# A change to a kernel

A Trainium2 kernel in Tile for eight cores. Each change is traced through the code before it is run; then its result is given, and at the end why.

## The inputs

From the reference program:

~~~python
D_MODEL = 2048
BATCH = 1
SEQ = 256
DEPTH = 1
ATT_WIDTH = D_MODEL // 2
ATT_HEAD_DIM = 64
ATT_HEADS = ATT_WIDTH // ATT_HEAD_DIM
ATT_KV_HEADS = 4
ATT_KV_WIDTH = ATT_KV_HEADS * ATT_HEAD_DIM
WINDOW = 128
ATT_BLOCK = 128
ML_WIDTH = D_MODEL // 2
ML_HEADS = 4
ML_HEAD_DIM = ML_WIDTH // ML_HEADS
ML_CHUNK = 64
CONV_WIDTH = 4
F_BIAS_LO = 3.0
F_BIAS_HI = 6.0
N_BRANCHES = 2
PEER_HEADS = 8
N_KEYS = 128
N_EXPERTS = N_KEYS * N_KEYS
PEER_KEY_DIM = 128
PEER_TOPK_HALF = 16
PEER_TOPK = 16
PEER_TOKEN_BLOCK = 128
EPS = 1e-6
NEG_INF = -1e30
IN_SIZES = (ATT_WIDTH, ATT_KV_WIDTH, ATT_KV_WIDTH,
            ML_WIDTH, ML_WIDTH, ML_WIDTH, ML_WIDTH, ML_HEADS, ML_HEADS,
            N_BRANCHES * D_MODEL)
IN_WIDTH = sum(IN_SIZES)
F_OFFSET = ATT_WIDTH + 2 * ATT_KV_WIDTH + 4 * ML_WIDTH + ML_HEADS
kernel_name = "hybrid_swa_mlstm_peer_block"
_drawn_inputs = setup_float32
def setup_float32(seed: int = 0) -> dict:
    key = jax.random.key(0)
    ks = jax.random.split(key, 20)
    f32 = jnp.float32
    def nrm(k, shape, scale):
        return jax.random.normal(k, shape, f32) * scale
    Dp = DEPTH
    b_in = nrm(ks[3], (Dp, IN_WIDTH), 0.02)
    b_in = b_in.at[:, F_OFFSET:F_OFFSET + ML_HEADS].add(jnp.linspace(F_BIAS_LO, F_BIAS_HI, ML_HEADS))
    return {
        "x": nrm(ks[0], (BATCH, SEQ, D_MODEL), 1.0),
        "norm_mix_g": 1.0 + nrm(ks[1], (Dp, D_MODEL), 0.02),
        "w_in": nrm(ks[2], (Dp, D_MODEL, IN_WIDTH), D_MODEL ** -0.5),
        "b_in": b_in,
        "conv_w": nrm(ks[4], (Dp, CONV_WIDTH, 2 * ML_WIDTH), CONV_WIDTH ** -0.5),
        "conv_b": nrm(ks[5], (Dp, 2 * ML_WIDTH), 0.02),
        "q_norm_g": 1.0 + nrm(ks[6], (Dp, ATT_HEAD_DIM), 0.02),
        "k_norm_g": 1.0 + nrm(ks[7], (Dp, ATT_HEAD_DIM), 0.02),
        "sinks": nrm(ks[8], (Dp, ATT_HEADS), 0.5),
        "ml_norm_g": 1.0 + nrm(ks[9], (Dp, ML_WIDTH), 0.02),
        "w_proj_att": nrm(ks[10], (Dp, ATT_WIDTH, D_MODEL), ATT_WIDTH ** -0.5),
        "w_proj_ml": nrm(ks[11], (Dp, ML_WIDTH, D_MODEL), ML_WIDTH ** -0.5),
        "w_out": nrm(ks[12], (Dp, D_MODEL, D_MODEL), D_MODEL ** -0.5),
        "norm_ffn_g": 1.0 + nrm(ks[13], (Dp, D_MODEL), 0.02),
        "w_peer_q": nrm(ks[14], (Dp, D_MODEL, PEER_HEADS * 2 * PEER_KEY_DIM), D_MODEL ** -0.5),
        "peer_keys": nrm(ks[15], (Dp, PEER_HEADS, 2, N_KEYS, PEER_KEY_DIM), PEER_KEY_DIM ** -0.5),
        "peer_u": nrm(ks[16], (Dp, N_EXPERTS, D_MODEL), D_MODEL ** -0.5),
        "peer_v": nrm(ks[17], (Dp, N_EXPERTS, D_MODEL), PEER_HEADS ** -0.5),
    }
def setup_float32(seed=0):
    import zlib
    import numpy as np
    out = dict(_drawn_inputs(seed))
    spreads = {}
    factors = {'norm_mix_g': 2.693,
     'conv_b': 36.402,
     'q_norm_g': 6.733,
     'k_norm_g': 6.597,
     'sinks': 143.628,
     'ml_norm_g': 15.082,
     'norm_ffn_g': 13.741}
    for name, (base, spread) in spreads.items():
        noise = np.random.default_rng([zlib.crc32(name.encode()), seed]).standard_normal(out[name].shape)
        drawn = base * np.exp(spread * noise) if base else spread * noise
        out[name] = __import__('jax').numpy.asarray(drawn.astype(out[name].dtype))
    for name, factor in factors.items():
        out[name] = (out[name] * factor).astype(out[name].dtype)
    return out
def setup_inputs():
    return {k: jnp.asarray(v).astype(jnp.bfloat16) for k, v in setup_float32(0).items()}
~~~

## The kernel

This version passes the check below. Parts that the changes do not touch are left out, as marked.

~~~python
import numpy as np
import concourse.bass as bass
import concourse.tile as tile
from concourse import mybir
F32 = mybir.dt.float32
F16 = mybir.dt.float16
BF = mybir.dt.bfloat16
U32 = mybir.dt.uint32
A = mybir.AluOpType
ACT = mybir.ActivationFunctionType
AX = mybir.AxisListType
EIGHT = ("core_a", "core_b", "hbm")
GROUPS = [list(range(8))]
EPS = 1e-6
# ... lines 15 to 28 left out
def kernel(tc: tile.TileContext, ins: dict, outs: list) -> None:
    nc = tc.nc
    V, S, G, T, D = nc.vector, nc.scalar, nc.gpsimd, nc.tensor, nc.sync
# ... lines 32 to 34 left out
    b_in = ins["b_in"]
    pid = D.partition_id()
    head = pid // 2
    S_pid = S.partition_id()
    S_head = S_pid // 2
# ... lines 40 to 48 left out
    ET = mybir.EngineType
# ... lines 50 to 54 left out
    ):
        def sb(shape, dt, name, tag=None):
            return kp.tile(shape, dt, name=name, tag=tag or name)
        def bank(name):
            return pm.tile([128, 512], F32, name=name, tag="bank")
        identb = sb([128, 128], BF, "identb")
        identh = sb([128, 128], F16, "identh")
        identf = sb([128, 128], F32, "identf")
# ... lines 63 to 68 left out
        G.affine_select(out=trif[:, 0:128], in_=trif[:, 0:128], pattern=[[1, 128]], compare_op=A.is_ge,
                        fill=0.0, base=0, channel_multiplier=-1)
        mbig = sb([128, 256], F32, "mbig")
        G.memset(mbig[:], 0.0)
        G.affine_select(out=mbig[:, 0:128], in_=mbig[:, 0:128], pattern=[[1, 128]], compare_op=A.is_ge,
                        fill=1e30, base=0, channel_multiplier=-1)
        mattn = sb([128, 2, 256], BF, "mattn")
        G.memset(mattn[:], 0.0)
        for h in range(2):
            G.affine_select(out=mattn[:, h, 0:128], in_=mattn[:, h, 0:128], pattern=[[1, 128]],
                            compare_op=A.is_gt, fill=NEG, base=0, channel_multiplier=-1)
            G.affine_select(out=mattn[:, h, 128:256], in_=mattn[:, h, 128:256], pattern=[[-1, 128]],
                            compare_op=A.is_ge, fill=NEG, base=0, channel_multiplier=1)
        onesh = sb([128, 128], F16, "onesh")
        G.memset(onesh[:], 1.0)
        onesb = sb([128, 128], BF, "onesb")
        G.memset(onesb[:], 1.0)
        onesf = sb([128, 128], F32, "onesf")
        G.memset(onesf[:], 1.0)
        iota2 = sb([128, 128, 2], F16, "iota2")
        G.iota(iota2[:], pattern=[[1, 128], [0, 2]], base=0, channel_multiplier=0,
               allow_small_or_imprecise_dtypes=True)
        iota16 = sb([128, 16], F16, "iota16")
        G.iota(iota16[:], pattern=[[1, 16]], base=0, channel_multiplier=0,
               allow_small_or_imprecise_dtypes=True)
        phalf = sb([128, 8], F32, "phalf")
        G.memset(phalf[:], -0.5)
        uT = [sb([128, 16, 128], BF, f"uT{e}") for e in range(16)]
        xownT = sb([128, 2, 256], BF, "xownT")
        sbc = sb([128, 256], F32, "sbc")
        scol = sb([128, 2], F32, "scol")
        r1 = sb([128, 2], F32, "r1")
        x2 = sb([128, 2, 256], F32, "x2")
        x2hi = sb([128, 2, 256], BF, "x2hi")
        x2lo = sb([128, 2, 256], BF, "x2lo")
        keysT = sb([128, 2, 128], BF, "keysT")
        li2 = sb([128, 16, 2], F16, "li2")
        pcol = sb([128, 48], F32, "pcol")
        wq_p = sb([128, 16, 256], BF, "wq_p", "wq_Am")
        yall = sb([128, 8, 516], F16, "yall", "y_WA")
        early = tc.sbuf_pool(name="early", bufs=1)
        ep = early.__enter__()
        def se(shape, dt, name, tag=None):
            return ep.tile(shape, dt, name=name, tag=tag or name)
        def after(inst, gate):
            if gate is not None:
                tc.add_manual_dep(inst.ins, gate.ins.name,
                                  mybir.DependencyInfo(mybir.DependencyClass.Sync, mybir.DependencyReason.DATA),
                                  reason="paced load")
        def wload(dst, c0, n):
            return D.dma_start(out=dst, in_=w_in[:, bass.ds(c0, n)].rearrange("(k p) c -> p k c", p=128))
        def u_load(e, gate=None):
            after(D.dma_start(out=uT[e][:].rearrange("p k f -> p (k f)"),
# ... lines 122 to 128 stand in the diff
                    V.tensor_copy(uT[e][:, 0:8, :], ps[:])
                else:
                    S.copy(uT[e][:, 8:16, :], ps[:])
        ms = tc.manual_schedule(engines={ET.PE, ET.Activation, ET.SP})
        ms.__enter__()
# ... lines 134 to 175 stand in the diff
        D.dma_start(out=gqk[:, 1, :], in_=ins["k_norm_g"][0:1, :].partition_broadcast(128))
        snk_b = se([128, 2], BF, "snk_b")
        D.dma_start(out=snk_b[:], in_=ins["sinks"][0:1, :].partition_broadcast(128))
        tab = se([128, 26], F32, "tab")
        D.dma_start(out=tab[:], in_=tab_d[bass.ds(pid, 1), :].partition_broadcast(128))
        sel = tab[:, 0:8]
# ... lines 182 to 200 stand in the diff
                c0 = (m // 2) * 8 + (m % 2) * 4 + i
# ... lines 202 to 220 stand in the diff
        def qk_proj(m):
            w = wmq if m < 2 else wmk
            ps = bank("qkps")
            for k in range(16):
                T.matmul(ps[:, 0:256], lhsT=w[:, k, (m % 2) * 128:(m % 2 + 1) * 128], rhs=xT[:, k, :],
                         start=k == 0, stop=k == 15)
            S.activation(xpre[:, m, 3:259], ps[:, 0:256], ACT.Identity, bias=pcol[:, 20 + m:21 + m])
        def qk_conv(m):
            pc = bank("cvps")
            for i in range(4):
                T.matmul(pc[:, 0:256], lhsT=diag[:, m * 4 + i, :], rhs=xpre[:, m, i:i + 256], start=i == 0, stop=i == 3)
            S.activation(qkT[:, m, :], pc[:, 0:256], ACT.Silu, bias=pcol[:, 16 + m:17 + m])
# ... lines 233 to 239 left out
        wg0 = se([128, 16, 256], BF, "wg0", "w_a")
        wg1 = se([128, 16, 256], BF, "wg1", "w_b")
        qd = se([128, 2, 128], F16, "qd")
        kd = se([128, 2, 2, 128], F16, "kd")
        G.memset(kd[:], 0.0)
# ... lines 245 to 254 left out
        V.tensor_scalar(out=gqs[:], in0=gqk[:, 0, :], scalar1=0.125, scalar2=None, op0=A.mult)
# ... lines 256 to 258 left out
        def att_proj(t):
            ps = bank("atps")
            T.matmul(ps[:, 0:264], lhsT=onesb[:], rhs=brow[:, 0:264], start=True, stop=False)
            for k in range(16):
                T.matmul(ps[:, 0:264], lhsT=xT[:, k, t * 128:(t + 1) * 128], rhs=wat[:, k, :], start=False, stop=k == 15)
            V.tensor_tensor(out=ift[:, t, :], in0=ps[:, 256:264], in1=sel, op=A.mult)
            V.tensor_reduce(out=iff[:, t, :], in_=ift[:, t, :].rearrange("p (a b) -> p a b", b=4), axis=AX.X, op=A.add)
            S.activation(sq3[:, t, :], ps[:, 0:192], ACT.Square, scale=0.125)
            V.tensor_reduce(out=ss3[:, t, :], in_=sq3[:, t, :].rearrange("p (h d) -> p h d", d=64), axis=AX.X, op=A.add)
            V.tensor_scalar(out=ss3[:, t, :], in0=ss3[:, t, :], scalar1=EPS, scalar2=None, op0=A.add)
            G.tensor_tensor(out=rr3[:, t, :], in0=ss3[:, t, :], in1=phalf[:, 0:3], op=A.pow)
            S.copy(va[:, t, :], ps[:, 192:256])
# ... lines 271 to 276 left out
        def mv_proj(t):
            ps = bank("mvps")
            T.matmul(ps[:, 0:256], lhsT=onesb[:], rhs=brow[:, 264:520], start=True, stop=False)
            for k in range(16):
                T.matmul(ps[:, 0:256], lhsT=xT[:, k, t * 128:(t + 1) * 128], rhs=wmv[:, k, :], start=False, stop=k == 15)
            S.copy(vm[:, t, :], ps[:, 0:256])
        att_proj(0)
        qk_conv(1)
        att_proj(1)
# ... lines 286 to 302 stand in the diff
        wou = se([128, 16, 256], BF, "wou", "w_d")
        D.dma_start(out=wpa, in_=ins["w_proj_att"][0].rearrange("(k p) c -> p k c", p=128))
        D.dma_start(out=wpm, in_=ins["w_proj_ml"][0].rearrange("(k p) c -> p k c", p=128))
        D.dma_start(out=wou[:], in_=ins["w_out"][0].rearrange("(k p) c -> p k c", p=128))
        xown = se([128, 2, 256], BF, "xown")
# ... lines 308 to 315 stand in the diff
        lfb = se([128, 2, 128], F32, "lfb", "t1_lfb")
        nlb = se([128, 2, 128], F32, "nlb", "t1_nlb")
        for t in range(2):
            V.tensor_scalar(out=ibc[:, t, :], in0=onesf[:], scalar1=iff[:, t, 0:1], scalar2=None, op0=A.mult)
            V.tensor_scalar(out=lfb[:, t, :], in0=onesf[:], scalar1=lf[:, t:t + 1], scalar2=None, op0=A.mult)
            V.tensor_scalar(out=nlb[:, t, :], in0=onesf[:], scalar1=lf[:, t:t + 1], scalar2=-1.0, op0=A.mult, op1=A.mult)
        pF = bank("pF")
# ... lines 323 to 326 left out
        T.matmul(pF[:, 256:384], lhsT=ibc[:, 0, :], rhs=identf[:], start=False, stop=False)
        T.matmul(pF[:, 384:512], lhsT=ibc[:, 1, :], rhs=identf[:], start=False, stop=True)
# ... lines 329 to 332 left out
        S.copy(Fb[:], pF[:, 0:256])
        V.tensor_tensor_scan(out=cb[:], data0=ab[:], data1=ab[:], initial=-3e38, op0=A.max, op1=A.max)
        acol = se([128, 2], F32, "acol")
        atmp = se([128, 128], F32, "atmp")
        for t in range(2):
            V.tensor_tensor(out=atmp[:], in0=ab[:, t * 128:(t + 1) * 128], in1=identf[:], op=A.mult)
            V.tensor_reduce(out=acol[:, t:t + 1], in_=atmp[:], axis=AX.X, op=A.add)
        Dm = se([128, 384], F32, "Dm")
# ... lines 341 to 346 stand in the diff
        S.activation(em[:], em[:], ACT.Exp, scale=-1.0)
        qT = se([128, 256], F16, "qT")
        kT = se([128, 2, 256], F16, "kT")
        for t in range(2):
            ps = pt.tile([128, 3, 128], F16, name="qkt", tag="tp")
            T.transpose(ps[:, 0, :], qd[:, t, :], identh[:])
            for h in range(2):
                T.transpose(ps[:, 1 + h, :], kd[:, t, h, :], identh[:])
            V.tensor_copy(qT[:, t * 128:(t + 1) * 128], ps[:, 0, :])
            V.tensor_copy(kT[:, :, t * 128:(t + 1) * 128], ps[:, 1:3, :])
        pS = bank("pS")
# ... lines 358 to 362 left out
        V.scalar_tensor_tensor(out=Sc[:], in0=pS[:, 0:384], scalar=1.0 / 16.0, in1=Dm[:], op0=A.mult, op1=A.mult)
        pn = [se([128, 2, 256], F16, f"pn{t}") for t in range(2)]
        def att_soft(t):
            nk = 128 if t == 0 else 256
            mo = 128 if t == 0 else 0
            ps = bank("sps")
            for h in range(2):
                o_ = ps[:, h * nk:(h + 1) * nk]
                T.matmul(o_, lhsT=identb[:], rhs=mattn[:, h, mo:256], start=True, stop=False)
# ... lines 372 to 381 left out
            for h in range(2):
                S.activation(pe_[:, h, 0:nk], ps[:, h * nk:(h + 1) * nk], ACT.Exp, bias=mx[:, h:h + 1], accum_out=z[:, h:h + 1])
            S.activation(es[:], es[:], ACT.Exp)
            V.tensor_tensor(out=z[:], in0=z[:], in1=es[:], op=A.add)
            V.reciprocal(z[:], z[:])
            for h in range(2):
# ... lines 388 to 400 stand in the diff
            T.matmul(pN[:, h * 256 + 128:(h + 1) * 256], lhsT=vm[:, 1, h * 128:(h + 1) * 128], rhs=Sc[:, 256:384], start=False, stop=True)
        sqn = se([128, 512], BF, "sqn")
        S.activation(sqn[:], pN[:], ACT.Square)
        hn = se([128, 256], F32, "hn", "t1_lfb")
        hn2 = se([128, 256], F32, "hn2", "t1_nlb")
        V.tensor_scalar(out=hn[:], in0=pN[:, 0:256], scalar1=hsel[:, 0:1], scalar2=None, op0=A.mult)
        V.scalar_tensor_tensor(out=hn2[:], in0=pN[:, 256:512], scalar=hsel[:, 1:2], in1=hn[:], op0=A.mult, op1=A.add)
        send1 = se([128, 2, 256], F16, "send1")
        pav = bank("pav")
        def att_out(t):
            nkt = 1 + t
            pT_ps = pt.tile([128, 4, 128], F16, name="pT_ps", tag="tp")
            pT = se([128, 4, 128], F16, f"pT{t}")
            for h in range(2):
                for j in range(nkt):
                    T.transpose(pT_ps[:, h * nkt + j, :], pn[t][:, h, j * 128:(j + 1) * 128], identh[:])
            V.tensor_copy(pT[:, 0:2 * nkt, :], pT_ps[:, 0:2 * nkt, :])
            return pT
        def att_av(t, pT):
            nkt = 1 + t
            for h in range(2):
                for j in range(nkt):
                    T.matmul(pav[h * 64:(h + 1) * 64, t * 128:(t + 1) * 128], lhsT=va[:, j, :], rhs=pT[:, h * nkt + j, :],
# ... lines 424 to 429 stand in the diff
        T.matmul(pD[:, 256:512], lhsT=onesb[:], rhs=sqn[:, 0:256], start=True, stop=False)
        T.matmul(pD[:, 256:512], lhsT=onesb[:], rhs=sqn[:, 256:512], start=False, stop=True)
# ... lines 432 to 434 left out
        V.tensor_tensor(out=dd[:], in0=dd[:], in1=em[:], op=A.max)
        V.scalar_tensor_tensor(out=dd[:], in0=dd[:], scalar=EPS, in1=dd[:], op0=A.mult, op1=A.mult)
        V.scalar_tensor_tensor(out=R[:], in0=pD[:, 256:512], scalar=1.0 / 256.0, in1=dd[:], op0=A.mult, op1=A.add)
        V.tensor_scalar(out=R[:], in0=R[:], scalar1=1e-18, scalar2=1e18, op0=A.max, op1=A.min)
        S.activation(R[:], R[:], ACT.Ln)
        V.scalar_tensor_tensor(out=R[:], in0=R[:], scalar=0.5, in1=so[:], op0=A.mult, op1=A.add)
        S.activation(R[:], R[:], ACT.Exp, scale=-1.0)
        V.scalar_tensor_tensor(out=send1[:, 1, :], in0=hn2[:], scalar=pcol[:, 29:30], in1=R[:], op0=A.mult, op1=A.mult)
        att_av(1, pT1)
        att_av(0, pT0)
        V.tensor_copy(send1[:, 0, :], pav[:, 0:256])
        e1 = se([128, 8, 2, 256], F16, "e1", "x_e1")
# ... lines 447 to 453 stand in the diff
            ps = bank("gps")
# ... lines 455 to 460 stand in the diff
                T.transpose(pxo[:, m * 2 + t, :], xown[:, t, m * 128:(m + 1) * 128], identb[:])
        V.tensor_copy(xownT[:].rearrange("p m (t q) -> p (m t) q", t=2), pxo[:])
        pkT = pt.tile([128, 2, 128], BF, name="pkT", tag="tp")
        for c in range(2):
            T.transpose(pkT[:, c, :], keys[:, c, :], identb[:])
        V.tensor_copy(keysT[:], pkT[:])
        sd = se([128, 2], F32, "sd")
        V.tensor_scalar(out=sd[:], in0=r1[:], scalar1=1.0, scalar2=None, op0=A.add)
        V.reciprocal(sd[:], sd[:])
        V.tensor_tensor(out=scol[:], in0=sd[:], in1=r1[:], op=A.mult)
        psb = bank("psb")
        sdg = se([128, 2, 128], F32, "sdg")
        for t in range(2):
            V.tensor_scalar(out=sdg[:, t, :], in0=identf[:], scalar1=scol[:, t:t + 1], scalar2=None, op0=A.mult)
            T.matmul(psb[:, t * 128:(t + 1) * 128], lhsT=onesf[:], rhs=sdg[:, t, :], start=True, stop=True)
        V.tensor_copy(sbc[:], psb[:, 0:256])
        pA = bank("pA")
        pM = bank("pM")
        gate = None
        for m in range(2):
            for k in range(8):
                g_ = T.matmul(pA[:, m * 256:(m + 1) * 256], lhsT=wpa[:, k, m * 128:(m + 1) * 128], rhs=e1[:, k, 0, :], start=k == 0, stop=k == 7)
# ... lines 483 to 491 stand in the diff
        for m in range(2):
            V.scalar_tensor_tensor(out=mg1[:, m * 256:(m + 1) * 256], in0=gt[:, m, :], scalar=1.0, in1=pA[:, m * 256:(m + 1) * 256],
                                   op0=A.add, op1=A.mult)
            V.scalar_tensor_tensor(out=mg2[:, m * 256:(m + 1) * 256], in0=gt[:, 2 + m, :], scalar=1.0, in1=pM[:, m * 256:(m + 1) * 256],
                                   op0=A.add, op1=A.mult)
            V.tensor_tensor(out=send2[:, m, :], in0=mg1[:, m * 256:(m + 1) * 256], in1=mg2[:, m * 256:(m + 1) * 256], op=A.add)
        e2 = se([128, 8, 2, 256], F16, "e2", "x_e2")
# ... lines 499 to 505 stand in the diff
        for m in range(2):
            for k in range(16):
# ... lines 508 to 518 stand in the diff
        for m in range(2):
            V.scalar_tensor_tensor(out=x2[:, m, :], in0=pO2[:, m * 256:(m + 1) * 256], scalar=0.5, in1=xownT[:, m, :], op0=A.mult, op1=A.add)
# ... lines 521 to 527 stand in the diff
                T.matmul(pq[:, t:t + 1], lhsT=sqz[:, m, t * 128:(t + 1) * 128], rhs=onesh[:, 0:1], start=m == 0, stop=m == 1)
        V.tensor_scalar(out=send3[:, 512:514], in0=pq[:, 0:2], scalar1=1.0 / 256.0, scalar2=None, op0=A.mult)
        V.scalar_tensor_tensor(out=send3[:, 514:516], in0=pq[:, 0:2], scalar=1.0 / 256.0, in1=send3[:, 512:514],
                               op0=A.mult, op1=A.subtract)
        V.tensor_copy(x2hi[:], x2[:])
        V.tensor_tensor(out=x2lo[:], in0=x2[:], in1=x2hi[:], op=A.subtract)
# ... lines 534 to 541 stand in the diff
        lp = late.__enter__()
        bpool = tc.sbuf_pool(name="bpool", bufs=2)
        bp = bpool.__enter__()
        def sl(shape, dt, name, tag=None):
            return lp.tile(shape, dt, name=name, tag=tag or name)
# ... lines 547 to 552 stand in the diff
        ss4 = sl([128, 4], F32, "ss4")
        V.tensor_reduce(out=ss4[:], in_=yall[:, :, 512:516].rearrange("p r t -> p t r"), axis=AX.X, op=A.add)
        V.tensor_tensor(out=ss2[:], in0=ss4[:, 0:2], in1=ss4[:, 2:4], op=A.add)
# ... lines 556 to 595 stand in the diff
        tif = sl([128, 4, 16], F16, "tif")
        cand = sl([128, 2, 256], F32, "cand")
        cand2 = sl([128, 2, 256], F32, "cand2")
        cv = sl([128, 2, 16], F32, "cv")
        cp = sl([128, 2, 16], U32, "cp")
        pau = sl([128, 2, 2, 16], U32, "pau")
        paf = sl([128, 2, 2, 16], F16, "paf")
        pk = sl([128, 2, 3, 16], F16, "pk")
        eq = sl([128, 16, 16], F16, "eq")
# ... lines 605 to 610 stand in the diff
                V.max(tv[:, a, 0:8], sc[:, a, :])
                V.max_index(ti[:, a, 0:8], tv[:, a, 0:8], sc[:, a, :])
                V.match_replace(sc2[:, a, :], tv[:, a, 0:8], sc[:, a, :], -3e38)
                V.max(tv[:, a, 8:16], sc2[:, a, :])
                V.max_index(ti[:, a, 8:16], tv[:, a, 8:16], sc2[:, a, :])
            V.tensor_copy(tif[:, 2 * t:2 * t + 2, :], ti[:, 2 * t:2 * t + 2, :])
            V.tensor_tensor(out=cand[:, t, :].rearrange("p (a b) -> p a b", b=16),
                            in0=tv[:, 2 * t, :].unsqueeze(2).to_broadcast([128, 16, 16]),
                            in1=tv[:, 2 * t + 1, :].unsqueeze(1).to_broadcast([128, 16, 16]), op=A.add)
            V.max(cv[:, t, 0:8], cand[:, t, :])
            V.max_index(cp[:, t, 0:8], cv[:, t, 0:8], cand[:, t, :])
# ... lines 622 to 630 stand in the diff
            for c in range(2):
                V.tensor_tensor(out=eq[:], in0=paf[:, t, c, :].unsqueeze(2).to_broadcast([128, 16, 16]),
                                in1=iota16[:].unsqueeze(1).to_broadcast([128, 16, 16]), op=A.is_equal)
# ... lines 634 to 639 stand in the diff
            ppk = pt.tile([16, 3, 128], F16, name="ppk", tag="tp")
# ... lines 641 to 651 stand in the diff
            a_ = Am[:, t * 64:(t + 1) * 64, :, :]
# ... lines 653 to 658 left out
        def w_piece(q):
            t, qq = q // 4, q % 4
            if qq == 0:
                am_build(t)
                Wt[t] = sb([128, 16, 128], F16, f"Wt{t}", f"uT{t}")
            Bm = bp.tile([128, 16, 128, 2], F16, name="Bm", tag="Bm")
            V.tensor_tensor(out=Bm[:], in0=iota2[:].unsqueeze(1).to_broadcast([128, 16, 128, 2]),
                            in1=ijg[t][:, 1, qq * 32:(qq + 1) * 32].rearrange("p (a b) -> p a b", b=2).unsqueeze(2).to_broadcast([128, 16, 128, 2]),
                            op=A.is_equal)
            pw = pu.tile([128, 512], F32, name="pw", tag="up")
            for tt in range(32):
                T.matmul(pw[:, tt * 16:(tt + 1) * 16], lhsT=Bm[:, tt // 2, :, tt % 2], rhs=Am[:, q * 16 + tt // 2, :, tt % 2],
                         start=True, stop=True)
# ... lines 672 to 705 stand in the diff
        fin = [sl([128, 256], BF, f"fin{t}") for t in range(2)]
        fall = [sb([128, 8, 256], BF, f"fall{t}", f"uT{8 + t}") for t in range(2)]
        def down(t, d4):
            ps = bank("ops")
            for j in range(4):
                d = d4 * 4 + j
                for i in range(16):
                    T.matmul(ps[:, j * 128:(j + 1) * 128], lhsT=vt[:, i, d * 128:(d + 1) * 128], rhs=WA[t][:, i, :],
                             start=i == 0, stop=i == 15)
            V.tensor_copy(oT[t][:, d4 * 4:d4 * 4 + 2, :].rearrange("p a f -> p (a f)"), ps[:, 0:256])
            S.copy(oT[t][:, d4 * 4 + 2:d4 * 4 + 4, :].rearrange("p a f -> p (a f)"), ps[:, 256:512])
# ... lines 717 to 721 left out
        def finish(t):
            ps = bank("fps")
            for m in range(2):
                o_ = ps[:, m * 128:(m + 1) * 128]
                T.matmul(o_, lhsT=x2hi[:, m, t * 128:(t + 1) * 128], rhs=identb[:], start=True, stop=False)
                T.matmul(o_, lhsT=x2lo[:, m, t * 128:(t + 1) * 128], rhs=identb[:], start=False, stop=False)
                for r in range(8):
                    T.matmul(o_, lhsT=oR[t][:, r, m * 128:(m + 1) * 128], rhs=identb[:], start=False, stop=r == 7)
            V.tensor_copy(fin[t][:], ps[:, 0:256])
            with tc.collective(replica_groups=GROUPS, shared_outs=[fall[t][:]], sems=1) as cc:
# ... lines 732 to 749 stand in the diff
        bpool.__exit__(None, None, None)
        late.__exit__(None, None, None)
~~~

## The check

Each version is built for the chip and then run in the instruction-level simulator with its race detector on. The run must end, and the outputs must be finite and agree with the reference within bounds. A version can fail by a data race, a semaphore race, a deadlock, NaN or inf, wrong values, a read of memory that it has not written, or a refusal by the build. The simulator fills memory that was never written with NaN and refuses most reads of bytes that still belong to an earlier tile. Tile gives a tile its slot at its first write; tiles of one tag take their slots in the order in which the code first writes them, while other ready work may be reordered; a deadlock over slots is found when the kernel is built.

## Change 1, to the kernel above

~~~diff
--- before.py
+++ after.py
@@ -122,7 +122,7 @@
                               in_=ins["peer_u"][0, e * 128:(e + 1) * 128, :]), gate)
         def u_flip(e):
             for hf in range(2):
-                ps = pu.tile([128, 8, 128], BF, name="ups", tag="up")
+                ps = (pu if hf == 0 else pm).tile([128, 8, 128], BF, name="ups", tag="up" if hf == 0 else "bank")
                 for k in range(8):
                     T.transpose(ps[:, k, :], uT[e][:, hf * 8 + k, :], identb[:])
                 if hf == 0:
@@ -134,42 +134,43 @@
         xt = se([128, 2, 2048], BF, "xt", "x_e1")
         for t in range(2):
             D.dma_start(out=xt[:, t, :], in_=x[t * 128:(t + 1) * 128, :])
-        prow = se([128, 128], BF, "prow")
-        G.memset(prow[:], 0.0)
+        prow = se([48, 128], BF, "prow")
+        cw = ins["conv_w"][0]
+        def bload(q, hd, j, n, c0):
+            q.dma_start(out=prow[j:j + n, :], in_=b_in[0, bass.ds(c0, n * 128)].rearrange("(k p) -> k p", p=128))
         S.dma_start(out=prow[32:48, :], in_=ins["norm_mix_g"][0].rearrange("(k p) -> k p", p=128))
-        cw = ins["conv_w"][0]
-        for j, base in ((0, 0), (1, 1024)):
-            for m in range(2):
-                S.dma_start(out=prow[j * 8 + m * 4:j * 8 + m * 4 + 4, :], in_=cw[:, bass.ds(base + m * 128 + S_head * 256, 128)])
-        for j, base in ((0, 0), (1, 1024)):
-            S.dma_start(out=prow[16 + 2 * j:18 + 2 * j, :],
-                        in_=ins["conv_b"][0, bass.ds(base + S_head * 256, 256)].rearrange("(k p) -> k p", p=128))
-        def bload(j, n, c0):
-            S.dma_start(out=prow[j:j + n, :], in_=b_in[0, bass.ds(c0, n * 128)].rearrange("(k p) -> k p", p=128))
-        bload(20, 2, 1536 + S_head * 256)
-        bload(22, 2, 2560 + S_head * 256)
-        bload(24, 1, 4608 + S_pid * 128)
-        bload(25, 2, 5640 + S_pid * 256)
-        bload(27, 2, 7688 + S_pid * 256)
-        S.dma_start(out=prow[29:30, :], in_=ins["ml_norm_g"][0:1, :])
-        S.dma_start(out=prow[30:32, :], in_=ins["norm_ffn_g"][0].rearrange("(k p) -> k p", p=128))
+        for m in range(2):
+            S.dma_start(out=prow[8 + m * 4:12 + m * 4, :], in_=cw[:, bass.ds(1024 + m * 128 + S_head * 256, 128)])
+        bload(S, S_head, 22, 2, 2560 + S_head * 256)
+        bload(S, S_head, 20, 2, 1536 + S_head * 256)
+        S.preload_act_table_set("silu_and_others")
         wat = se([128, 16, 264], BF, "wat", "w_d")
         wmk = se([128, 16, 256], BF, "wmk", "w_a")
         wmq = se([128, 16, 256], BF, "wmq", "w_b")
         wmv = se([128, 16, 256], BF, "wmv", "w_c")
         wo = se([128, 16, 128], BF, "wo")
         wload(wmk[:], 2560 + head * 256, 256)
+        for m in range(2):
+            D.dma_start(out=prow[m * 4:4 + m * 4, :], in_=cw[:, bass.ds(m * 128 + head * 256, 128)])
+        for j, base in ((0, 0), (1, 1024)):
+            D.dma_start(out=prow[16 + 2 * j:18 + 2 * j, :],
+                        in_=ins["conv_b"][0, bass.ds(base + head * 256, 256)].rearrange("(k p) -> k p", p=128))
+        bload(D, head, 24, 1, 4608 + pid * 128)
+        bload(D, head, 25, 2, 5640 + pid * 256)
+        bload(D, head, 27, 2, 7688 + pid * 256)
+        D.dma_start(out=prow[29:30, :], in_=ins["ml_norm_g"][0:1, :])
+        D.dma_start(out=prow[30:32, :], in_=ins["norm_ffn_g"][0].rearrange("(k p) -> k p", p=128))
         wload(wmq[:], 1536 + head * 256, 256)
         wload(wat[:, :, 0:128], pid * 128, 128)
+        wload(wat[:, :, 128:192], 1024 + head * 64, 64)
+        wload(wat[:, :, 192:256], 1280 + head * 64, 64)
+        wload(wat[:, :, 256:264], 5632, 8)
         brow = se([128, 520], BF, "brow")
         G.memset(brow[:], 0.0)
         D.dma_start(out=brow[0:1, 256:264], in_=b_in[0:1, 5632:5640])
         D.dma_start(out=brow[0:1, 0:128], in_=b_in[0:1, bass.ds(pid * 128, 128)])
         D.dma_start(out=brow[0:1, 128:192], in_=b_in[0:1, bass.ds(1024 + head * 64, 64)])
         D.dma_start(out=brow[0:1, 192:256], in_=b_in[0:1, bass.ds(1280 + head * 64, 64)])
-        wload(wat[:, :, 128:192], 1024 + head * 64, 64)
-        wload(wat[:, :, 192:256], 1280 + head * 64, 64)
-        wload(wat[:, :, 256:264], 5632, 8)
         D.dma_start(out=brow[0:1, 264:520], in_=b_in[0:1, bass.ds(3584 + head * 256, 256)])
         gqk = se([128, 2, 64], BF, "gqk")
         D.dma_start(out=gqk[:, 0, :], in_=ins["q_norm_g"][0:1, :].partition_broadcast(128))
@@ -182,19 +183,37 @@
         hsel = tab[:, 8:10]
         wload(wmv[:], 3584 + head * 256, 256)
         wload(wo[:], 4608 + pid * 128, 128)
-        for e in range(3):
-            u_load(e)
+        u_load(0)
+        u_load(1)
         xn = se([128, 2, 2048], F16, "xn", "x_e2")
-        ssx = se([128, 2], F32, "ssx")
-        for t in range(2):
-            S.activation(xn[:, t, :], xt[:, t, :], ACT.Square, scale=2048.0 ** -0.5, accum_out=ssx[:, t:t + 1])
-            V.tensor_scalar(out=ssx[:, t:t + 1], in0=ssx[:, t:t + 1], scalar1=EPS, scalar2=None, op0=A.add)
-            G.tensor_tensor(out=r1[:, t:t + 1], in0=ssx[:, t:t + 1], in1=phalf[:, 0:1], op=A.pow)
+        ssx = se([128, 2, 2], F32, "ssx")
+        ssv = se([128, 2], F32, "ssv")
+        for t in range(2):
+            S.activation(xn[:, t, 0:1024], xt[:, t, 0:1024], ACT.Square, scale=2048.0 ** -0.5, accum_out=ssx[:, t, 0:1])
+            V.scalar_tensor_tensor(out=xn[:, t, 1024:2048], in0=xt[:, t, 1024:2048], scalar=1.0 / 2048.0, in1=xt[:, t, 1024:2048],
+                                   op0=A.mult, op1=A.mult, accum_out=ssx[:, t, 1:2])
+            V.scalar_tensor_tensor(out=ssv[:, t:t + 1], in0=ssx[:, t, 0:1], scalar=EPS, in1=ssx[:, t, 1:2], op0=A.add, op1=A.add)
+            G.tensor_tensor(out=r1[:, t:t + 1], in0=ssv[:, t:t + 1], in1=phalf[:, 0:1], op=A.pow)
             V.tensor_scalar(out=xn[:, t, :], in0=xt[:, t, :], scalar1=r1[:, t:t + 1], scalar2=None, op0=A.mult)
         pps = pt.tile([128, 48], BF, name="pps", tag="tp")
-        T.transpose(pps[:], prow[0:48, :], identb[0:48, 0:48])
-        V.tensor_copy(pcol[:], pps[:])
-        gmix = pcol[:, 32:48]
+        xT = se([128, 16, 256], F16, "xT")
+        xps = [pm.tile([128, 4, 256], F16, name="xps", tag="bank") for kq in range(4)]
+        for t in range(2):
+            for kq in range(4):
+                for k4 in range(4):
+                    k = kq * 4 + k4
+                    T.transpose(xps[kq][:, k4, t * 128:(t + 1) * 128], xn[:, t, k * 128:(k + 1) * 128], identh[:])
+            if t == 0:
+                T.transpose(pps[:], prow[:], identb[0:48, 0:48])
+                V.tensor_copy(pcol[:], pps[:])
+                gmix = pcol[:, 32:48]
+        for kq in range(4):
+            for k4 in range(4):
+                k = kq * 4 + k4
+                if k4 % 2 == 0:
+                    S.activation(xT[:, k, :], xps[kq][:, k4, :], ACT.Copy, scale=gmix[:, k:k + 1])
+                else:
+                    V.tensor_scalar(out=xT[:, k, :], in0=xps[kq][:, k4, :], scalar1=gmix[:, k:k + 1], scalar2=None, op0=A.mult)
         diag = se([128, 16, 128], BF, "diag")
         for m in (2, 3, 0, 1):
             for i in range(4):
@@ -202,19 +221,6 @@
                 V.tensor_scalar(out=diag[:, m * 4 + i, :], in0=identb[:], scalar1=pcol[:, c0:c0 + 1], scalar2=None, op0=A.mult)
         gbh = se([128, 4], F32, "gbh")
         V.tensor_scalar(out=gbh[:], in0=pcol[:, 25:29], scalar1=0.5, scalar2=None, op0=A.mult)
-        xT = se([128, 16, 256], F16, "xT")
-        for kq in range(4):
-            ps = pt.tile([128, 4, 256], F16, name="xps", tag="tp")
-            for t in range(2):
-                for k4 in range(4):
-                    k = kq * 4 + k4
-                    T.transpose(ps[:, k4, t * 128:(t + 1) * 128], xn[:, t, k * 128:(k + 1) * 128], identh[:])
-            for k4 in range(4):
-                k = kq * 4 + k4
-                if k4 % 2 == 0:
-                    S.activation(xT[:, k, :], ps[:, k4, :], ACT.Copy, scale=gmix[:, k:k + 1])
-                else:
-                    V.tensor_scalar(out=xT[:, k, :], in0=ps[:, k4, :], scalar1=gmix[:, k:k + 1], scalar2=None, op0=A.mult)
         xpre = se([128, 4, 260], F16, "xpre", "t2_2")
         V.memset(xpre[:, :, 0:3], 0.0)
         qkT = se([128, 4, 256], F16, "qkT")
@@ -286,17 +292,15 @@
         nf = se([128, 2], F32, "nf")
         lf = se([128, 2], F32, "lf")
         mf = se([128, 2], F32, "mf")
-        dum = se([128, 2], F32, "dum")
         V.scalar_tensor_tensor(out=nf[:], in0=iff[:, :, 1], scalar=-1.0, in1=iff[:, :, 1], op0=A.mult, op1=A.min)
-        S.activation(dum[:], onesf[:, 0:2], ACT.Ln)
+        S.preload_act_table_set("natural_log_exp_and_others")
         S.activation(nf[:], nf[:], ACT.Exp)
         S.activation(nf[:], nf[:], ACT.Ln, bias=1.0)
         mv_proj(0)
-        mv_proj(1)
         wload(wg0[:], 5640 + pid * 256, 256)
         wload(wg1[:], 7688 + pid * 256, 256)
-        for e in range(3, 6):
-            u_load(e)
+        u_load(2)
+        u_load(3)
         wpam = se([128, 16, 256], BF, "wpam", "w_c")
         wpa = wpam[:, 0:8, :]
         wpm = wpam[:, 8:16, :]
@@ -308,8 +312,10 @@
         D.dma_start(out=xown[:], in_=x[:, bass.ds(pid * 256, 256)].rearrange("(t p) c -> p t c", p=128))
         keys = se([128, 2, 128], BF, "keys")
         D.dma_start(out=keys[:], in_=ins["peer_keys"][0, 0].rearrange("c n k -> n c k"))
-        u_load(6)
-        u_load(7)
+        for e in range(4, 8):
+            u_load(e)
+        D.dma_start(out=wq_p[:], in_=ins["w_peer_q"][0].rearrange("(k p) c -> p k c", p=128))
+        u_load(8)
         V.tensor_scalar(out=mf[:], in0=iff[:, :, 1], scalar1=0.0, scalar2=None, op0=A.min)
         V.tensor_tensor(out=lf[:], in0=mf[:], in1=nf[:], op=A.subtract)
         ibc = se([128, 2, 128], F32, "ibc", "t1_ibc")
@@ -341,6 +347,7 @@
         V.scalar_tensor_tensor(out=Dm[:, 0:256], in0=cb[:], scalar=acol[:, 0:1], in1=mbig[:], op0=A.subtract, op1=A.max)
         V.scalar_tensor_tensor(out=Dm[:, 256:384], in0=cb[:, 128:256], scalar=acol[:, 1:2], in1=mbig[:, 0:128],
                                op0=A.subtract, op1=A.max)
+        mv_proj(1)
         S.activation(Dm[:], Dm[:], ACT.Exp, scale=-1.0)
         em = se([128, 256], F32, "em")
         V.tensor_tensor(out=em[:], in0=Fb[:], in1=cb[:], op=A.add)
@@ -388,13 +395,6 @@
                 V.tensor_scalar(out=pn[t][:, h, 0:nk], in0=pe_[:, h, 0:nk], scalar1=z[:, h:h + 1], scalar2=None, op0=A.mult)
         att_soft(1)
         att_soft(0)
-        pO = bank("pO")
-        for k in range(16):
-            T.matmul(pO[:, 0:256], lhsT=wo[:, k, :], rhs=xT[:, k, :], start=k == 0, stop=k == 15)
-        so = se([128, 256], F32, "so", "t1_ibc")
-        V.tensor_scalar(out=so[:], in0=pO[:, 0:256], scalar1=pcol[:, 24:25], scalar2=-40.0, op0=A.add, op1=A.max)
-        S.activation(so[:], so[:], ACT.Exp, scale=-1.0)
-        S.activation(so[:], so[:], ACT.Ln, bias=1.0)
         pN = bank("pN")
         for h in range(2):
             T.matmul(pN[:, h * 256:(h + 1) * 256], lhsT=vm[:, 0, h * 128:(h + 1) * 128], rhs=Sc[:, 0:256], start=True, stop=False)
@@ -424,6 +424,13 @@
                              start=j == 0, stop=j == nkt - 1)
         pT1 = att_out(1)
         pT0 = att_out(0)
+        pO = bank("pO")
+        for k in range(16):
+            T.matmul(pO[:, 0:256], lhsT=wo[:, k, :], rhs=xT[:, k, :], start=k == 0, stop=k == 15)
+        so = se([128, 256], F32, "so", "t1_ibc")
+        V.tensor_scalar(out=so[:], in0=pO[:, 0:256], scalar1=pcol[:, 24:25], scalar2=-40.0, op0=A.add, op1=A.max)
+        S.activation(so[:], so[:], ACT.Exp, scale=-1.0)
+        S.activation(so[:], so[:], ACT.Ln, bias=1.0)
         pD = bank("pD")
         T.matmul(pD[:, 0:256], lhsT=onesh[:], rhs=Sc[:, 0:256], start=True, stop=False)
         T.matmul(pD[:, 128:256], lhsT=onesh[:], rhs=Sc[:, 256:384], start=False, stop=True)
@@ -447,7 +454,7 @@
         with tc.collective(replica_groups=GROUPS, shared_outs=[e1[:]], sems=1) as cc:
             n = cc.remote_dma_broadcast_einops(e1[:], send1[:], remote_sem=cc.sems[0], repeat="R p a f -> S p R a f")
             cc.wait_inc(cc.sems[0], n, acquire=[e1[:]])
-        S.activation(dum[:], onesf[:, 0:2], ACT.Gelu)
+        S.preload_act_table_set("gelu_and_others")
         gt = se([128, 4, 256], F16, "gt")
         for j in range(4):
             w = wg0 if j < 2 else wg1
@@ -455,6 +462,8 @@
             for k in range(16):
                 T.matmul(ps[:, 0:256], lhsT=w[:, k, (j % 2) * 128:(j % 2 + 1) * 128], rhs=xT[:, k, :], start=k == 0, stop=k == 15)
             S.activation(gt[:, j, :], ps[:, 0:256], ACT.Tanh, bias=gbh[:, j:j + 1], scale=0.5)
+        for e in range(4):
+            u_flip(e)
         pxo = pt.tile([128, 4, 128], BF, name="pxo", tag="tp")
         for m in range(2):
             for t in range(2):
@@ -483,9 +492,9 @@
                 gate = gate or g_
             for k in range(8):
                 T.matmul(pM[:, m * 256:(m + 1) * 256], lhsT=wpm[:, k, m * 128:(m + 1) * 128], rhs=e1[:, k, 1, :], start=k == 0, stop=k == 7)
-        u_load(8, gate)
-        u_load(9)
+        u_load(9, gate)
         u_load(10)
+        u_load(11)
         mg1 = se([128, 512], F32, "mg1", "t2_0")
         mg2 = se([128, 512], F32, "mg2", "t2_1")
         send2 = se([128, 2, 256], F16, "send2")
@@ -499,7 +508,7 @@
         with tc.collective(replica_groups=GROUPS, shared_outs=[e2[:]], sems=1) as cc:
             n = cc.remote_dma_broadcast_einops(e2[:], send2[:], remote_sem=cc.sems[0], repeat="R p a f -> S p R a f")
             cc.wait_inc(cc.sems[0], n, acquire=[e2[:]])
-        for e in range(5):
+        for e in range(4, 8):
             u_flip(e)
         pO2 = bank("pO2")
         gate = None
@@ -508,11 +517,10 @@
                 g_ = T.matmul(pO2[:, m * 256:(m + 1) * 256], lhsT=wou[:, k, m * 128:(m + 1) * 128], rhs=e2[:, k // 2, k % 2, :],
                               start=k == 0, stop=k == 15)
                 gate = gate or g_
-        u_load(11, gate)
-        u_load(12)
+        u_load(12, gate)
         u_load(13)
         u_load(14)
-        after(D.dma_start(out=wq_p[:], in_=ins["w_peer_q"][0].rearrange("(k p) c -> p k c", p=128)), None)
+        u_load(15)
         zt = se([128, 2, 256], F32, "zt", "t2_2")
         send3 = se([128, 516], F16, "send3")
         sqz = se([128, 2, 256], F16, "sqz")
@@ -521,7 +529,7 @@
             V.tensor_tensor(out=zt[:, m, :], in0=x2[:, m, :], in1=sbc[:], op=A.mult)
             S.activation(sqz[:, m, :], zt[:, m, :], ACT.Square)
             V.tensor_scalar(out=send3[:, m * 256:(m + 1) * 256], in0=zt[:, m, :], scalar1=pcol[:, 30 + m:31 + m], scalar2=None, op0=A.mult)
-        u_flip(5)
+        u_flip(8)
         pq = bank("pq")
         for t in range(2):
             for m in range(2):
@@ -534,8 +542,7 @@
         with tc.collective(replica_groups=GROUPS, shared_outs=[yall[:]], sems=1) as cc:
             n = cc.remote_dma_broadcast_einops(yall[:], send3[:], remote_sem=cc.sems[0], repeat="R p f -> S p R f")
             cc.wait_inc(cc.sems[0], n, acquire=[yall[:]])
-        u_load(15)
-        for e in range(6, 12):
+        for e in range(9, 16):
             u_flip(e)
         early.__exit__(None, None, None)
         late = tc.sbuf_pool(name="late", bufs=1)
@@ -547,6 +554,9 @@
         vt = sl([128, 16, 2048], BF, "vt")
         def v_load(i, gate=None):
             after(D.dma_start(out=vt[:, i, :], in_=ins["peer_v"][0, i * 128:(i + 1) * 128, :]), gate)
+        ms.__exit__(None, None, None)
+        ms = tc.manual_schedule(engines={ET.PE, ET.Activation, ET.SP, ET.DVE})
+        ms.__enter__()
         ss2 = sl([128, 2], F32, "ss2")
         r2 = sl([128, 2], F32, "r2")
         se2 = sl([128, 2], F32, "se2")
@@ -556,40 +566,41 @@
         V.scalar_tensor_tensor(out=se2[:], in0=scol[:], scalar=EPS, in1=scol[:], op0=A.mult, op1=A.mult)
         V.scalar_tensor_tensor(out=ss2[:], in0=ss2[:], scalar=1.0 / 8.0, in1=se2[:], op0=A.mult, op1=A.add)
         G.tensor_tensor(out=r2[:], in0=ss2[:], in1=phalf[:, 0:2], op=A.pow)
+        r2h = sl([128, 2], F32, "r2h")
+        V.tensor_scalar(out=r2h[:], in0=r2[:], scalar1=0.5, scalar2=None, op0=A.mult)
+        rdg = sl([128, 2, 128], F32, "rdg")
+        prb = bank("prb")
+        for t in range(2):
+            V.tensor_scalar(out=rdg[:, t, :], in0=identf[:], scalar1=r2[:, t:t + 1], scalar2=None, op0=A.mult)
         pqp = bank("pqp")
+        qpT = sl([128, 2, 256], F16, "qpT")
         gate = None
         for c in range(2):
             for k in range(16):
                 g_ = T.matmul(pqp[:, c * 256:(c + 1) * 256], lhsT=wq_p[:, k, c * 128:(c + 1) * 128],
                               rhs=yall[:, k // 2, (k % 2) * 256:(k % 2 + 1) * 256], start=k == 0, stop=k == 15)
                 gate = gate or g_
+            S.copy(qpT[:, c, :], pqp[:, c * 256:(c + 1) * 256])
+            if c == 0:
+                for t in range(2):
+                    T.matmul(prb[:, t * 128:(t + 1) * 128], lhsT=onesf[:], rhs=rdg[:, t, :], start=True, stop=True)
         v_load(0, gate)
         v_load(1)
         v_load(2)
-        qpT = sl([128, 2, 256], F16, "qpT")
-        S.copy(qpT[:, 0, :], pqp[:, 0:256])
-        S.copy(qpT[:, 1, :], pqp[:, 256:512])
-        rdg = sl([128, 2, 128], F32, "rdg")
-        prb = bank("prb")
-        for t in range(2):
-            V.tensor_scalar(out=rdg[:, t, :], in0=identf[:], scalar1=r2[:, t:t + 1], scalar2=None, op0=A.mult)
-            T.matmul(prb[:, t * 128:(t + 1) * 128], lhsT=onesf[:], rhs=rdg[:, t, :], start=True, stop=True)
         rbc = sl([128, 256], F16, "rbc")
         V.tensor_copy(rbc[:], prb[:, 0:256])
         xs = sl([128, 8, 2, 256], F16, "xs", "xs_oT")
         for r in range(8):
             V.tensor_tensor(out=xs[:, r, :, :], in0=yall[:, r, 0:512].rearrange("p (m f) -> p m f", m=2),
                             in1=rbc[:].unsqueeze(1).to_broadcast([128, 2, 256]), op=A.mult)
-        u_flip(12)
-        psc = bank("psc")
+        def scores():
+            psc = bank("psc")
+            for t in range(2):
+                for c in range(2):
+                    T.matmul(psc[:, (t * 2 + c) * 128:(t * 2 + c + 1) * 128], lhsT=qpT[:, c, t * 128:(t + 1) * 128],
+                             rhs=keysT[:, c, :], start=True, stop=True)
+            S.copy(sc[:].rearrange("p a n -> p (a n)"), psc[:])
         sc = sl([128, 4, 128], F32, "sc")
-        for t in range(2):
-            for c in range(2):
-                T.matmul(psc[:, (t * 2 + c) * 128:(t * 2 + c + 1) * 128], lhsT=qpT[:, c, t * 128:(t + 1) * 128],
-                         rhs=keysT[:, c, :], start=True, stop=True)
-        S.copy(sc[:].rearrange("p a n -> p (a n)"), psc[:])
-        for e in range(13, 16):
-            u_flip(e)
         tv = sl([128, 4, 16], F32, "tv")
         ti = sl([128, 4, 16], U32, "ti")
         sc2 = sl([128, 4, 128], F32, "sc2")
@@ -605,6 +616,7 @@
         nmx = sl([128, 2], F32, "nmx")
         zg = sl([128, 2], F32, "zg")
         ge = sl([128, 2, 16], F32, "ge")
+        gd = sl([128, 2, 16], F32, "gd")
         ijg = [sl([128, 3, 128], F16, f"ijg{t}") for t in range(2)]
         def topk(t):
             for a in (2 * t, 2 * t + 1):
@@ -622,9 +634,8 @@
             V.match_replace(cand2[:, t, :], cv[:, t, 0:8], cand[:, t, :], -3e38)
             V.max(cv[:, t, 8:16], cand2[:, t, :])
             V.max_index(cp[:, t, 8:16], cv[:, t, 8:16], cand2[:, t, :])
-            V.scalar_tensor_tensor(out=nmx[:, t:t + 1], in0=cv[:, t, 0:1], scalar=-1.0, in1=r2[:, t:t + 1], op0=A.mult, op1=A.mult)
-            S.activation(ge[:, t, :], cv[:, t, :], ACT.Exp, bias=nmx[:, t:t + 1], scale=r2[:, t:t + 1], accum_out=zg[:, t:t + 1])
-            S.activation(dum2[:], onesf[:, 0:2], ACT.Gelu)
+            V.scalar_tensor_tensor(out=nmx[:, t:t + 1], in0=cv[:, t, 0:1], scalar=-1.0, in1=r2h[:, t:t + 1], op0=A.mult, op1=A.mult)
+            S.activation(ge[:, t, :], cv[:, t, :], ACT.Tanh, bias=nmx[:, t:t + 1], scale=r2h[:, t:t + 1])
             V.tensor_scalar(out=pau[:, t, 0, :], in0=cp[:, t, :], scalar1=4, scalar2=None, op0=A.logical_shift_right)
             V.tensor_scalar(out=pau[:, t, 1, :], in0=cp[:, t, :], scalar1=15, scalar2=None, op0=A.bitwise_and)
             V.tensor_copy(paf[:, t, :, :], pau[:, t, :, :])
@@ -634,6 +645,10 @@
                 V.tensor_tensor(out=eq[:], in0=eq[:], in1=tif[:, 2 * t + c, :].unsqueeze(1).to_broadcast([128, 16, 16]), op=A.mult)
                 with nc.allow_low_precision(reason="a sum with one nonzero integer below 128"):
                     V.tensor_reduce(out=pk[:, t, c, :], in_=eq[:], axis=AX.X, op=A.add)
+            V.tensor_scalar(out=gd[:, t, :], in0=ge[:, t, :], scalar1=-1.0, scalar2=1.0, op0=A.mult, op1=A.add)
+            V.reciprocal(gd[:, t, :], gd[:, t, :])
+            V.scalar_tensor_tensor(out=ge[:, t, :], in0=ge[:, t, :], scalar=1.0, in1=gd[:, t, :], op0=A.add, op1=A.mult,
+                                   accum_out=zg[:, t:t + 1])
             V.reciprocal(zg[:, t:t + 1], zg[:, t:t + 1])
             V.tensor_scalar(out=pk[:, t, 2, :], in0=ge[:, t, :], scalar1=zg[:, t:t + 1], scalar2=None, op0=A.mult)
         def route(t):
@@ -641,11 +656,10 @@
             for c in range(3):
                 T.transpose(ppk[:, c, :], pk[:, t, c, :], identh[:])
             send4 = sl([16, 3, 128], F16, f"send4{t}")
-            V.tensor_copy(send4[:], ppk[:])
+            S.copy(send4[:], ppk[:])
             with tc.collective(replica_groups=GROUPS, shared_outs=[ijg[t][:]], sems=1) as cc:
                 n = cc.remote_dma_broadcast_einops(ijg[t][:], send4[:], remote_sem=cc.sems[0], repeat="R p a f -> S (R p) a f")
                 cc.wait_inc(cc.sems[0], n, acquire=[ijg[t][:]])
-        dum2 = sl([128, 2], F32, "dum2")
         Am = sb([128, 128, 16, 2], F16, "Am", "wq_Am")
         act = sl([128, 16, 256], F16, "act", "act_oR")
         def am_build(t):
@@ -672,34 +686,28 @@
             S.copy(Wt[t][:, :, qq * 32:(qq + 1) * 32], pw[:].rearrange("p (t i) -> p i t", i=16))
         Wt = [None, None]
         WA = [None, None]
-        for i2 in range(8):
-            ps = bank("aps")
+        ps = None
+        for i in range(16):
+            if i % 2 == 0:
+                ps = bank("aps")
             gate = None
-            for j in range(2):
-                i = i2 * 2 + j
-                for k in range(16):
-                    g_ = T.matmul(ps[:, j * 256:(j + 1) * 256], lhsT=uT[i][:, k, :], rhs=xs[:, k // 2, k % 2, :],
-                                  start=k == 0, stop=k == 15)
-                    gate = gate or g_
-            if i2 < 7:
-                v_load(3 + 2 * i2, gate)
-                if i2 < 6:
-                    v_load(4 + 2 * i2)
-            S.activation(act[:, i2 * 2:i2 * 2 + 2, :].rearrange("p a f -> p (a f)"), ps[:], ACT.Gelu)
-            if i2 == 0:
-                topk(0)
-            if i2 == 2:
+            for k in range(16):
+                g_ = T.matmul(ps[:, (i % 2) * 256:(i % 2 + 1) * 256], lhsT=uT[i][:, k, :], rhs=xs[:, k // 2, k % 2, :],
+                              start=k == 0, stop=k == 15)
+                gate = gate or g_
+                if i == 0 and k == 13:
+                    scores()
+                    topk(0)
+            if i < 13:
+                v_load(3 + i, gate)
+            S.activation(act[:, i, :], ps[:, (i % 2) * 256:(i % 2 + 1) * 256], ACT.Gelu)
+            if i == 3:
                 route(0)
                 topk(1)
-            if i2 == 4:
+            if i == 7:
                 route(1)
-            if i2 == 5:
-                w_piece(0)
-            if i2 == 6:
-                w_piece(1)
-            if i2 == 7:
-                w_piece(2)
-                w_piece(3)
+            if 9 <= i <= 12:
+                w_piece(i - 9)
         WA = [sb([128, 16, 128], F16, f"WA{t}", f"uT{2 + t}") for t in range(2)]
         oT = [sb([128, 16, 128], BF, f"oT{t}", f"uT{4 + t}") for t in range(2)]
         oR = [sb([128, 8, 256], BF, f"oR{t}", f"uT{6 + t}") for t in range(2)]
@@ -732,18 +740,26 @@
                 n = cc.remote_dma_broadcast_einops(fall[t][:], fin[t][:], remote_sem=cc.sems[0], repeat="R p f -> S p R f")
                 cc.wait_inc(cc.sems[0], n, acquire=[fall[t][:]])
             D.dma_start(out=out[0, t * 128:(t + 1) * 128, :].rearrange("p (r c) -> p r c", r=8), in_=fall[t][:])
-        for i2 in range(8):
-            V.tensor_tensor(out=WA[0][:, 2 * i2:2 * i2 + 2, :], in0=Wt[0][:, 2 * i2:2 * i2 + 2, :],
-                            in1=act[:, 2 * i2:2 * i2 + 2, 0:128], op=A.mult)
-        for d4 in range(4):
-            down(0, d4)
-            w_piece(4 + d4)
+        def mix(t, a, b):
+            V.tensor_tensor(out=WA[t][:, a:b, :], in0=Wt[t][:, a:b, :], in1=act[:, a:b, t * 128:(t + 1) * 128], op=A.mult)
+        w_piece(4)
+        mix(0, 0, 12)
+        w_piece(5)
+        mix(0, 12, 14)
+        mix(0, 14, 16)
+        down(0, 0)
+        w_piece(6)
+        down(0, 1)
+        w_piece(7)
+        mix(1, 0, 16)
+        down(0, 2)
+        down(0, 3)
         exchange(0)
-        V.tensor_tensor(out=WA[1][:], in0=Wt[1][:], in1=act[:, :, 128:256], op=A.mult)
-        for d4 in range(4):
-            down(1, d4)
-            if d4 == 1:
-                finish(0)
+        down(1, 0)
+        down(1, 1)
+        finish(0)
+        down(1, 2)
+        down(1, 3)
         exchange(1)
         finish(1)
         ms.__exit__(None, None, None)
~~~

### Trace

1. The hunks, in order:
- `u_flip`: half 1 moves from `pu`/"up" to `pm`/"bank".
- Prologue: `prow` becomes [48,128] with no memset; its loads split over queues S and D; an ACT table preload; `wat` loads reordered.
- RMS: `ssx` [128,2,2], new `ssv`; half of each square sum moves to DVE. `xps` becomes four "bank" tiles held together.
- `dum` removed; `mv_proj(1)` moved past `Dm`; u_loads and `wq_p` moved earlier.
- `pO`/`so` moved behind `att_out`; u_flips redistributed.
- Late part: DVE joins a second `manual_schedule`; `r2h`, `gd` added; `scores()` runs inside matmul group i=0; softmax by Tanh; loop per `i`; `mix` replaces the WA multiplies.

2. Does `prow` without a memset leave rows unwritten? Queue S writes 32–47, 8–11 and 12–15 (`8 + m*4:12 + m*4`), 22–23, 20–21. Queue D writes 0–3, 4–7, 16–17, 18–19, 24, 25–26, 27–28, 29, 30–31. The union is 0..47 and the transpose reads exactly `prow[:]`. Base 1024 belonged to j=1, rows 8–15, as now. `hd` is unused, and each `c0` uses `S_head` on S and `head`/`pid` on D, so each expression matches its issuing engine. All bytes are covered.

3. Is r1 still right? ACT sums (x·2048^-0.5)² over columns 0..1023; DVE sums x·(1/2048)·x over 1024..2047; `ssv` is first + EPS + second. That is the mean square plus EPS. Both scratch outputs in `xn` are rewritten by the later `tensor_scalar` on all 2048 columns, a tracked write-after-write on the same tile. The operands are SBUF and the scalars immediates, so the DVE form is legal.

4. `xps`: 4·256·2 = 2048 bytes, one bank each. At t=0 PE first-writes kq 0,1,2,3; the reads come only after t=1. So four "bank" slots must be live together, with `pps` separate under "tp". With fewer than four slots in `pm`, the first write of kq=3 would wait on a release behind later PE work, a deadlock at build. The bufs counts are in the left-out lines 50–54. Eight banks divide over `pm`, `pt` and `pu`, so four is possible; no printed line refutes it. Nothing else printed holds a "bank" tile then: the projections come later, and `u_flip` later still. `gmix` is bound at t=0, before its first read. ACT and DVE reading one xps bank are kept apart by Tile's same-bank dependencies.

5. `mv_proj(1)` now stands after the `wpa`/`wpm` loads in code, yet it reads `wmv`, which shares tag "w_c" with `wpam`. Does the load overwrite `wmv` early? The release of `wmv` depends on all its accessors, the later-coded matmuls included, so `wpa` on SP waits for them. Does that close a cycle? SP stalls at `wpa`, holding back `wpm`, `wou`, `xown`, `keys`, u_load 4–8 and `wq_p`. The PE path to `mv_proj(1)` is the `pF` matmuls from `ibc`, `lfb`, `nlb`, `trif` and `identf`; then `xT`, `brow`, `wmv`, whose loads on SP all stand before `wpa`. ACT before it needs `pF` and earlier data. None needs a stalled load. First writes of the tag remain wmv, then wpam. Per-engine order gives no cycle. An ordering imposed across engines would, but no printed line shows one.

6. `vm[:,1]` is written by `mv_proj(1)` before `pN` reads it. `so` is written after `pO`, and its finished value is read first by the R formula, further down. `ibc`, its predecessor in "t1_ibc", has its last printed read in the `pF` matmuls. `pav` takes its slot at `att_av(1)`, so `pO`, `pD` and `pav` add at most a few banks.

7. `u_flip`: [128,8,128] bf16 is 2048 bytes, so "bank" fits it. Each half's copy overwrites only the eight blocks already transposed. Loads precede flips: 0–3 and 4–8 are emitted ahead of their flips, 9–11 after `pA`, 12–15 after `pO2`; flips 9–15 come last. `u_load(15)` is therefore not lost. `wq_p` is the first tile of "wq_Am" and has no predecessor to wait on.

8. Late DVE order: `r2h`, `rdg`, then `rbc`. PE: pqp c=0, then `prb`, then c=1. `rdg` needs `r2` from G and no later PE work. The c=1 `start` clears bits in `pqp` after group c=0 is complete; the evacuation and the new writes share a bank and are serialized by Tile.

9. `scores()` at i=0, k=13: `psc` is another tile, hence another bank, so its `start=True` does not touch the open group in `aps`. `qpT` and `keysT` are already written, and `sc` exists when the closure is called. ACT order: `sc` copy, Tanh for topk(0), Gelu(0). The Tanh waits for DVE's `nmx`, which waits for `sc`; k=14,15 wait for neither. At i=1 the start clears a finished group and writes only columns 256–511; the Gelu(0) read is ordered first. No cycle follows.

10. Softmax: y = r2(cv−cv0)/2 ≤ 0, and (1+tanh y)/(1−tanh y) = exp(2y). `gd` is in (0.5,1] because 1−tanh is in [1,2). The accumulator sums to at least about 1, so the reciprocal is finite. For very negative y, 1+tanh loses relative accuracy, but the absolute error is tiny beside that sum. The bias uses `r2h` consistently with the scale. Every reader of `gd`, `zg` and `ge` follows its writer.

11. Loop: i=0 issues v_load(3), i=7 v_load(10), i=12 v_load(15); with 0–2 all sixteen load once. Route(0) at i=3, topk(1) also; route(1) at 7; pieces 0..3 at i=9..12. Wt0 takes uT0's slot, last read at i=0. `Am` follows `wq_p`, whose readers ended before the loop. `send4` by `S.copy` is a PSUM read that ACT may make.

12. Tail: `mix(0,…)` covers 0–12, 12–14, 14–16 before `down(0,0)`; piece 7 precedes `mix(1,0,16)`, which precedes `down(1,0)`. Bm has two slots: piece 6 waits for piece 4's PE reads, earlier in PE order than `down(0,0)`. DVE then makes piece 6's Bm after the `down(0,0)` copy, while PE's piece 6 comes after `down(0,0)`. The waits all point backwards. `WA`, `oT` and `oR` take slots of uT2..uT7, and their first writes stand in the code after all sixteen up-matmuls.

13. `dum` and `dum2` have no remaining printed reader. The set names passed to the preload are plausible: the Trainium skill names `gelu_and_others` and `natural_log_exp_and_others` and says the compiler inserts a load before any activation needing one. It does not name `silu_and_others`. SBUF growth is about 130 bytes in `late`; the total cannot be formed.

14. Weighing: no certain fault appears. The riskiest new access is `wpa` into the slot of `wmv`, closed by the release waiting on all accessors and by the absence of any dependence on a stalled SP load before `mv_proj(1)`. The residual risk is four simultaneous `xps` banks, whose pool size is unseen; its form would be a deadlock. The forecast is a pass.

Verdict before the run: it passes the check (chance of passing: 77 in 100).

### Result

The version passed the check.

## Why change 1 passed

A near version read memory that it had not written, or went out of bounds:

~~~text
concourse.bass_interp.WorkerFailure: Worker process crashed during simulation: 1 (exit code 1), 2 (exit code 1), 3 (exit code 1), 4 (exit code 1), 5 (exit code 1), 6 (exit code 1), 7 (exit code 1), 8 (exit code 1)
Worker 1 raised ValueError: prow_189: access pattern [[256, 4], [1, 256]] at element offset 1024, with 2-byte elements, spans bytes [0, 512) of each partition, counted from the tensor's first byte there, but the tensor's bytes there are [0, 256). On trn2 a run past the end does not wrap into the next partition: it lands on whatever is allocated after the tensor in the same one. Keep the access inside the tensor, or allocate one tensor that covers the whole range
[cut]
~~~

From that version to this one:

~~~diff
--- before.py
+++ after.py
@@ -140,7 +140,6 @@
             q.dma_start(out=prow[j:j + n, :], in_=b_in[0, bass.ds(c0, n * 128)].rearrange("(k p) -> k p", p=128))
         S.dma_start(out=prow[32:48, :], in_=ins["norm_mix_g"][0].rearrange("(k p) -> k p", p=128))
-        for j, base in ((1, 1024), (0, 0)):
-            S.dma_start(out=prow[j * 8:j * 8 + 8, :].rearrange("(t m) p -> t m p", m=2),
-                        in_=cw[:, bass.ds(base + S_head * 256, 256)].rearrange("t (m p) -> t m p", p=128))
+        for m in range(2):
+            S.dma_start(out=prow[8 + m * 4:12 + m * 4, :], in_=cw[:, bass.ds(1024 + m * 128 + S_head * 256, 128)])
         bload(S, S_head, 22, 2, 2560 + S_head * 256)
         bload(S, S_head, 20, 2, 1536 + S_head * 256)
@@ -152,4 +151,6 @@
         wo = se([128, 16, 128], BF, "wo")
         wload(wmk[:], 2560 + head * 256, 256)
+        for m in range(2):
+            D.dma_start(out=prow[m * 4:4 + m * 4, :], in_=cw[:, bass.ds(m * 128 + head * 256, 128)])
         for j, base in ((0, 0), (1, 1024)):
             D.dma_start(out=prow[16 + 2 * j:18 + 2 * j, :],
@@ -217,5 +218,5 @@
         for m in (2, 3, 0, 1):
             for i in range(4):
-                c0 = (m // 2) * 8 + i * 2 + m % 2
+                c0 = (m // 2) * 8 + (m % 2) * 4 + i
                 V.tensor_scalar(out=diag[:, m * 4 + i, :], in0=identb[:], scalar1=pcol[:, c0:c0 + 1], scalar2=None, op0=A.mult)
         gbh = se([128, 4], F32, "gbh")
~~~

The most exposed line is the new loading of the convolution taps into `prow`. The passing version uses `S.dma_start(out=prow[8 + m * 4:12 + m * 4, :], ...)` and `D.dma_start(out=prow[m * 4:4 + m * 4, :], ...)`. Each destination is a plain slice of four partitions by 128 elements, matched to four rows of `cw`, so partitions come only from the leading dimension.

The near version wrote `prow[j * 8:j * 8 + 8, :].rearrange("(t m) p -> t m p", m=2)`. There m steps a whole partition in a later dimension. The message shows the folded result: `[[256, 4], [1, 256]]` at offset 1024 (row 8 times 128, the j=1 load). It spans 512 bytes where `prow` has 256 per partition.

The deciding rule is in the message: a run past the tensor's end does not wrap into the next partition. The Trainium skill's DMA page gives the ground: the partition comes from dim 0 only. On a chip that page expects stray writes; the near version on a chip is not run.

The row order changed with the load. The near version's `i * 2 + m % 2` fits tap-major rows. The passing `(m % 2) * 4 + i` fits m-major rows: m=3, i=2 reads column 14, which the second load of rows 12–15 wrote as its third row.

The trace in hindsight. The forecast was right. Step 2 comes nearest: it lists rows 8–11, 12–15, 0–3 and 4–7 and shows that 0..47 are covered. It does not ask whether each destination stays in its partition's 256 bytes, nor test the `c0` of `diag` against the row order, two points on which the near version differs. Step 1 is too broad in one clause: `u_load` 8, 11 and 15 moved earlier, but 2, 4 and 5 moved later. 

Step 4 left the `pm` slot count open, in left-out lines; the pass settles that four `xps` tiles can be live together. Step 5 named `trif` in matmuls whose lines are left out; the pass settles that the `wpa` load makes no deadlock there. Step 13 called the preload set names plausible; the pass settles that `silu_and_others` is accepted.

To carry over. When a load into SBUF is split or merged, check that the SBUF side steps partitions only in its leading dimension and stays within the tile's bytes per partition, and that the column index reading the rows follows the new row order.
